# Rework of the closing RMS norm: first-half rows normalised inside the second FFN's down projection, last row split into column halves

A Trainium2 kernel in raw Bass, reviewed for correctness before it was run.

## The reference

~~~python
import jax, jax.numpy as jnp
from jax import lax
import numpy as np
D_MODEL = 1024
BATCH = 1
SEQ = 1024
DEPTH = 1
D_MIX = D_MODEL
C_CONV = D_MIX // 2
V_HEAD = 64
N_HEADS = (D_MIX - C_CONV) // V_HEAD
QK_NOPE = 64
QK_ROPE = 32
QK_HEAD = QK_NOPE + QK_ROPE
Q_LORA = D_MODEL // 4
KV_LORA = D_MODEL // 8
CONV_K = 31
CONV_PAD = CONV_K // 2
D_FF = 256 * ((8 * D_MODEL // 3 + 255) // 256)
N_MOD = 9
W_IN_COLS = 2 * C_CONV + Q_LORA + KV_LORA + QK_ROPE
ROPE_THETA = 10000.0
Q_BLOCK = 128
EPS = 1e-6
kernel_name = "hybrid_conv_mla_macaron_adaln_encoder"
def _rms(x):
    xf = x.astype(jnp.float32)
    return (xf * lax.rsqrt(jnp.mean(xf * xf, axis=-1, keepdims=True) + EPS)).astype(x.dtype)
def _layernorm(x, g, b):
    xf = x.astype(jnp.float32)
    mu = jnp.mean(xf, axis=-1, keepdims=True)
    var = jnp.mean(jnp.square(xf - mu), axis=-1, keepdims=True)
    return ((xf - mu) * lax.rsqrt(var + 1e-5)).astype(x.dtype) * g + b
def _modulate(x, shift, scale):
    return _rms(x) * (1 + scale[:, None, :]) + shift[:, None, :]
def _swiglu(x, w_gate, w_up, w_down):
    return (jax.nn.silu(x @ w_gate) * (x @ w_up)) @ w_down
def _rope(x, cos, sin):
    half = x.shape[-1] // 2
    x1, x2 = x[..., :half], x[..., half:]
    return jnp.concatenate([x1 * cos - x2 * sin, x2 * cos + x1 * sin], axis=-1)
def _attention(q, k, v):
    B, S, H, Dq = q.shape
    nb = S // Q_BLOCK
    qb = q.reshape(B, nb, Q_BLOCK, H, Dq).transpose(1, 0, 2, 3, 4)
    scale = Dq ** -0.5
    def one_block(qblk):
        s = jnp.einsum('bqhd,bkhd->bhqk', qblk, k, preferred_element_type=jnp.float32) * scale
        p = jax.nn.softmax(s, axis=-1).astype(v.dtype)
        return jnp.einsum('bhqk,bkhd->bqhd', p, v)
    o = lax.map(one_block, qb)
    return o.transpose(1, 0, 2, 3, 4).reshape(B, S, H * v.shape[-1])
def setup_inputs(seed: int = 0) -> dict:
    key = jax.random.key(seed)
    ks = jax.random.split(key, 24)
    def w(k, shape, fan_in):
        return jax.random.normal(k, shape, jnp.float32) * (fan_in ** -0.5)
    def gain(k, shape):
        return 1.0 + 0.01 * jax.random.normal(k, shape, jnp.float32)
    def bias(k, shape):
        return 0.01 * jax.random.normal(k, shape, jnp.float32)
    L = DEPTH
    return {
        "x": jax.random.normal(ks[0], (BATCH, SEQ, D_MODEL), jnp.float32),
        "c": jax.random.normal(ks[1], (BATCH, D_MODEL), jnp.float32),
        "positions": jnp.broadcast_to(jnp.arange(SEQ, dtype=jnp.int32), (BATCH, SEQ)),
        "w_ada": w(ks[2], (L, D_MODEL, N_MOD * D_MODEL), D_MODEL),
        "b_ada": bias(ks[3], (L, N_MOD * D_MODEL)),
        "ffn1_wg": w(ks[4], (L, D_MODEL, D_FF), D_MODEL),
        "ffn1_wu": w(ks[5], (L, D_MODEL, D_FF), D_MODEL),
        "ffn1_wd": w(ks[6], (L, D_FF, D_MODEL), D_FF),
        "w_in": w(ks[7], (L, D_MODEL, W_IN_COLS), D_MODEL),
        "g_q_lat": gain(ks[8], (L, Q_LORA)),
        "g_kv_lat": gain(ks[9], (L, KV_LORA)),
        "w_q_up": w(ks[10], (L, Q_LORA, N_HEADS * QK_HEAD), Q_LORA),
        "w_kv_up": w(ks[11], (L, KV_LORA, N_HEADS * (QK_NOPE + V_HEAD)), KV_LORA),
        "g_q_head": gain(ks[12], (L, QK_HEAD)),
        "g_k_head": gain(ks[13], (L, QK_HEAD)),
        "conv_w": w(ks[14], (L, CONV_K, 1, C_CONV), CONV_K),
        "conv_b": bias(ks[15], (L, C_CONV)),
        "g_conv_ln": gain(ks[16], (L, C_CONV)),
        "b_conv_ln": bias(ks[17], (L, C_CONV)),
        "w_out": w(ks[18], (L, D_MIX, D_MODEL), D_MIX),
        "ffn2_wg": w(ks[19], (L, D_MODEL, D_FF), D_MODEL),
        "ffn2_wu": w(ks[20], (L, D_MODEL, D_FF), D_MODEL),
        "ffn2_wd": w(ks[21], (L, D_FF, D_MODEL), D_FF),
        "g_final": gain(ks[22], (L, D_MODEL)),
    }
def reference(x, c, positions, w_ada, b_ada, ffn1_wg, ffn1_wu, ffn1_wd, w_in,
              g_q_lat, g_kv_lat, w_q_up, w_kv_up, g_q_head, g_k_head,
              conv_w, conv_b, g_conv_ln, b_conv_ln, w_out,
              ffn2_wg, ffn2_wu, ffn2_wd, g_final):
    B, S, _ = x.shape
    inv_freq = 1.0 / (ROPE_THETA ** (jnp.arange(0, QK_ROPE, 2, dtype=jnp.float32) / QK_ROPE))
    ang = positions.astype(jnp.float32)[..., None] * inv_freq
    cos = jnp.cos(ang)[:, :, None, :].astype(x.dtype)
    sin = jnp.sin(ang)[:, :, None, :].astype(x.dtype)
    sc = jax.nn.silu(c)
    h = x
    for i in range(DEPTH):
        mod = sc @ w_ada[i] + b_ada[i]
        (sh1, s1, g1, shm, smx, gm, sh2, s2, g2) = jnp.split(mod, N_MOD, axis=-1)
        h = h + 0.5 * g1[:, None, :] * _swiglu(_modulate(h, sh1, s1), ffn1_wg[i], ffn1_wu[i], ffn1_wd[i])
        n = _modulate(h, shm, smx)
        z = n @ w_in[i]
        o1 = 2 * C_CONV
        o2 = o1 + Q_LORA
        o3 = o2 + KV_LORA
        u, cq, ckv, kr = z[..., :o1], z[..., o1:o2], z[..., o2:o3], z[..., o3:]
        a = u[..., :C_CONV] * jax.nn.sigmoid(u[..., C_CONV:])
        a = lax.conv_general_dilated(a, conv_w[i], window_strides=(1,),
                                     padding=[(CONV_PAD, CONV_PAD)],
                                     dimension_numbers=('NWC', 'WIO', 'NWC'),
                                     feature_group_count=C_CONV) + conv_b[i]
        a = jax.nn.silu(_layernorm(a, g_conv_ln[i], b_conv_ln[i]))
        q = ((_rms(cq) * g_q_lat[i]) @ w_q_up[i]).reshape(B, S, N_HEADS, QK_HEAD)
        kv = ((_rms(ckv) * g_kv_lat[i]) @ w_kv_up[i]).reshape(B, S, N_HEADS, QK_NOPE + V_HEAD)
        k_nope, v = kv[..., :QK_NOPE], kv[..., QK_NOPE:]
        k_rope = jnp.broadcast_to(kr[:, :, None, :], (B, S, N_HEADS, QK_ROPE))
        k = jnp.concatenate([k_nope, k_rope], axis=-1)
        q = _rms(q) * g_q_head[i]
        k = _rms(k) * g_k_head[i]
        q = jnp.concatenate([q[..., :QK_NOPE], _rope(q[..., QK_NOPE:], cos, sin)], axis=-1)
        k = jnp.concatenate([k[..., :QK_NOPE], _rope(k[..., QK_NOPE:], cos, sin)], axis=-1)
        att = _attention(q, k, v)
        mix = jnp.concatenate([a, att], axis=-1) @ w_out[i]
        h = h + gm[:, None, :] * mix
        h = h + 0.5 * g2[:, None, :] * _swiglu(_modulate(h, sh2, s2), ffn2_wg[i], ffn2_wu[i], ffn2_wd[i])
        h = _rms(h) * g_final[i]
    return h
_drawn_inputs = setup_inputs
def setup_inputs(seed=0):
    import zlib
    import numpy as np
    out = dict(_drawn_inputs(seed))
    spreads = {}
    factors = {'b_ada': 4.855,
     'g_q_lat': 8.0,
     'g_kv_lat': 8.0,
     'g_q_head': 8.0,
     'g_k_head': 8.0,
     'conv_b': 8.0,
     'g_conv_ln': 8.0,
     'b_conv_ln': 8.0,
     'g_final': 5.628}
    for name, (base, spread) in spreads.items():
        noise = np.random.default_rng([zlib.crc32(name.encode()), seed]).standard_normal(out[name].shape)
        drawn = base * np.exp(spread * noise) if base else spread * noise
        out[name] = __import__('jax').numpy.asarray(drawn.astype(out[name].dtype))
    for name, factor in factors.items():
        out[name] = (out[name] * factor).astype(out[name].dtype)
    return out
~~~

## The kernel before

This version passed the check below.

Parts that the change does not touch are left out, as marked.

~~~python
from contextlib import ExitStack
import numpy as np
import concourse.bass as bass
from concourse import mybir
from concourse.alu_op_type import AluOpType as ALU
ACT = mybir.ActivationFunctionType
AX_X = mybir.AxisListType.X
F32 = mybir.dt.float32
F32R = mybir.dt.float32r
I32 = mybir.dt.int32
P = 128
HALF = 512
EPS = 1e-6
HI, LO = 0, 1
PASSES = ((HI, HI), (HI, LO), (LO, HI))
def build(nc, A, out):
    D = A["x"].shape[2]
    S = A["x"].shape[1]
    FF = A["ffn1_wg"].shape[2]
    KC = D // P
    NT = S // P
    NH = S // HALF
    THALF = NT // NH
    CPG = 2
    GROUPS = FF // (CPG * P)
    GW = CPG * P
    CH = A["conv_b"].shape[1]
    CONV_K = A["conv_w"].shape[1]
    QL, KVL = A["g_q_lat"].shape[1], A["g_kv_lat"].shape[1]
    QK = A["g_q_head"].shape[1]
    NHD = A["w_q_up"].shape[2] // QK
    VH = (D - CH) // NHD
    NOPE = A["w_kv_up"].shape[2] // NHD - VH
    ROPE = QK - NOPE
    W_IN_L = QL + KVL + ROPE
    N_MOD = A["w_ada"].shape[2] // D
# ... lines 37 to 45 left out
    CONV_PAD = CONV_K // 2
    INV_FREQ = [float(np.float32(1) / np.float32(np.float32(10000.0) ** np.float32(j / ROPE))) for j in range(0, ROPE, 2)]
    ROUND = 12582912.0
    TWO_PI = (6.28125, 0.0019354820251464844, 2 * np.pi - 6.28125 - 0.0019354820251464844)
    PI_IN = 3.1415925
    with ExitStack() as ctx:
        def sem(name):
            return ctx.enter_context(nc.semaphore(name))
        def region(size, *variants):
            made = []
            for v in variants:
                with ExitStack() as inner:
                    used = 0
                    for name, shape, dt in v:
                        used += int(np.prod(shape[1:])) * 4
                        made.append(inner.enter_context(nc.sbuf_tensor(name, shape, dt)))
                    assert used <= size, (v, used, size)
            ctx.enter_context(nc.sbuf_tensor(f"region_{made[0].name}", [P, size // 4], F32))
            return made
        def sb(name, shape, dt=F32):
            return ctx.enter_context(nc.sbuf_tensor(name, shape, dt))
        KB = 1024
        ident = sb("ident", [P, P])
        ones = sb("ones", [P, P])
        CC = CH // P
        V_BADA, V_C = 0, N_MOD * KC
        V_CB = V_C + KC
        V_LG, V_LB = V_CB + CC, V_CB + 2 * CC
        V_GQ, V_GKV = V_CB + 3 * CC, V_CB + 3 * CC + QL // P
        NV = V_GKV + KVL // P
# ... lines 76 to 83 left out
        NZ = W_IN_L // 2
        ACW = S + CONV_K + 1
        HC = KC // 2
        FORM = [P, 2, HC, HALF]
# ... lines 88 to 104 left out
        X = (xh, xl)
# ... lines 106 to 112 left out
        EX = (E0, E1)
# ... lines 114 to 122 left out
        CZ = (czh, czl)
# ... lines 124 to 128 left out
        BLOCK_KC = ((0, 1), (2, 3, 4), (5, 6, 7))
# ... lines 130 to 151 left out
        ps = ctx.enter_context(nc.psum_tensor("ps", [P, 8, HALF], F32))
        MISC = 7
# ... lines 154 to 170 left out
        h_dram = nc.dram_tensor("h_saved_rows", (P, NT, D), F32).ap()
# ... lines 172 to 191 left out
        class Count:
            def __init__(self, of, base=0):
                self.sem, self.base = of, base
            def __call__(self, n):
                return self.sem, self.base + n
        TAIL = 3
        P_OUTS = THALF * (2 + 1 + 2 + 2 + 3 + 2)
        FORMS_1, FIRST_1 = 14 * (GROUPS - 1), 2 * (GROUPS - 1)
        IN_GLU = {"g_in": 32, "u_in": 32, "gu_hi": 8, "gu_lo": 8, "gu_mm": 8, "silu": 8, "mul": 8}
        GATE_UP = ("g_in", "u_in", "gu_hi", "gu_lo", "gu_mm", "silu", "mul")
        IN_A_FFN = {"g_in": 16 * GROUPS, "u_in": 16 * GROUPS, "gu_hi": 4, "gu_lo": 4, "gu_mm": 4, "silu": 4, "mul": 4,
# ... lines 203 to 209 left out
        ffn_sem = {what: sem(f"ffn_{what}") for what in IN_A_FFN}
        def counts(sems, base):
            g = Sems()
            (g.g_in, g.u_in, g.gu_hi, g.gu_lo, g.gu_mm, g.silu, g.mul) = (Count(sems[w], base[w]) for w in GATE_UP)
            return g
        def ffn_sems(n):
# ... lines 216 to 226 left out
            g.r_in = of(*(f"r_in{i}" for i in range(6)))
            g.row_half, = of("row_half")
            g.hid = nc.dram_tensor(f"ffn{n}_hidden", (7, GROUPS, P, HALF), F32).ap()
            return g
        t_add, t_hi, t_lo, g1_in = sem("t_add"), sem("t_hi"), sem("t_lo"), sem("g1_in")
        ns = [Norm(0, ((4, 5, 6), (6, 4, 5, 7)), True), Norm(1, ((4, 5, 6, 7), (4, 5, 6)), False),
              Norm(2, ((2, 3, 7), (4, 5, 6)), True)]
        ns[0].aside = XS[:, NT - 1]
        ns[1].aside = base[:, 0:2].rearrange("p a b -> p (a b)")
        ns[2].aside = grow[:]
        FINAL = 3 * NT
        gfin = XS[:, THALF + 2]
        fs = [ffn_sems(0), ffn_sems(1)]
        fs[0].rows_in, fs[1].rows_in = 32, 48
        fs[0].tail, fs[0].more = TAIL, 0
        fs[1].tail, fs[1].more = TAIL + 2, 2
        U = counts(ffn_sem, IN_A_FFN)
        h_saved, h_back = sem("h_saved"), [sem(f"h_back{n}") for n in range(2)]
        small_in, lat_in = sem("small_in"), [sem("lat_in0"), sem("lat_in1")]
        up_in = [sem("wq_in"), sem("wkv_in")]
        pads, pos_ok, trig_ok, cw_ok = sem("pads"), sem("pos_ok"), sem("trig_ok"), sem("cw_ok")
        wl_hi, wl_lo, lat_mm, z_sq, z_rstd = (sem(n) for n in (
            "wl_hi", "wl_lo", "lat_mm", "z_sq", "z_rstd"))
        z_turned, z_hi, z_lo = sem("z_turned"), sem("z_hi"), sem("z_lo")
        up_scaled, up_hi, up_lo, up_mm, up_out = (sem(n) for n in ("up_scaled", "up_hi", "up_lo", "up_mm", "up_out"))
        qk_sq, kn_out, qk_sum_t, qk_sum, qk_mean, qk_rstd, rope = (sem(n) for n in (
            "qk_sq", "kn_out", "qk_sum_t", "qk_sum", "qk_mean", "qk_rstd", "rope"))
        grot_in, dve_step, cs_ok, tap0, rot_step = sem("grot_in"), sem("dve_step"), sem("cs_ok"), sem("tap0"), sem("rot_step")
        conv = sem("conv")
        prod_ok, conv_add = sem("prod_ok"), sem("conv_add")
        slot_q, slot_k, k_ones = sem("slot_q"), sem("slot_k"), sem("k_ones")
        qk_turned, qk_hi, qk_lo = sem("qk_turned"), sem("qk_hi"), sem("qk_lo")
        max_mm, s_max, m_row, m_ok = (sem(n) for n in ("max_mm", "s_max", "m_row", "m_ok"))
        s_mm, s_exp, pv_mm, pv_rec, pv_out = (sem(n) for n in ("s_mm", "s_exp", "pv_mm", "pv_rec", "pv_out"))
        v_ok, pv_copied = sem("v_ok"), sem("pv_copied")
        ln_mean, ln_mm, ln_act, ln_pool, ln_dve = (sem(n) for n in ("ln_mean", "ln_mm", "ln_act", "ln_pool", "ln_dve"))
        wo_in, wo_scaled, wo_hi, wo_lo = [sem("wo_in0"), sem("wo_in1")], sem("wo_scaled"), sem("wo_hi"), sem("wo_lo")
        mix_hi, mix_lo, mix_mm, mix_added = sem("mix_hi"), sem("mix_lo"), sem("mix_mm"), sem("mix_added")
        gfin_in, o_ok = sem("gfin_in"), sem("o_ok")
        def sp_load_gu(e, f, w, g):
            if not (isinstance(g, int) and g == 0):
                e.wait_ge(*f.gu_lo(g * (2 * CPG)))
            e.dma_start(rawg[:], w[0][:, :, bass.ds(g * GW, GW)]).then_inc(f.g_in.sem, 16)
            e.dma_start(rawu[:], w[1][:, :, bass.ds(g * GW, GW)]).then_inc(f.u_in.sem, 16)
        def act_hi_gu(e, f, g, c, gate_free, ms=(0, 1)):
            for m in ms:
                raw = (rawg, rawu)[m]
                e.wait_ge(*(f.g_in, f.u_in)[m](g * 16 + 16))
                if m == 0 and gate_free is not None:
                    e.wait_ge(*f.gu_mm(gate_free))
                e.activation(W1[:, c, m, HI], raw[:, :, c * P:(c + 1) * P], ACT.Copy).then_inc(f.gu_hi.sem, 1)
        def dve_lo_gu(e, f, g, c, m):
            raw = (rawg, rawu)[m]
# ... lines 280 to 283 left out
        STEPS = [(0, 0), (0, 1), (1, 0), (1, 1)]
        FIRST_STEPS = [(0, 0), (1, 0), (0, 1), (1, 1)]
# ... lines 286 to 325 left out
        PRODUCTS_OF = 7
        K_P1, K_P2, K_P3, K_P6, K_P7, K_P5, K_P4 = range(PRODUCTS_OF)
        RIGHT = (B11, B21, B22, T2, T3, T1, T4)
        Q11, Q12, Q21, Q22 = range(4)
        FIRST_M = 2
        LAST_M = 2 * GROUPS - 1
        ROW_M = FIRST_M + 7
        RING = 8
        OUTS = ("C11", "U2", "V", "C22", "W", "C12", "C21")
        QUARTERS = ("C11", "C22", "C12", "C21")
        STORED_FROM = {"C11": A11, "C12": S1_, "C21": A12, "C22": A22}
        QUARTER = {"C11": Q11, "C12": Q12, "C21": Q21, "C22": Q22}
# ... lines 338 to 373 left out
        def act_left_hi(e, f, M, k):
# ... lines 375 to 381 left out
            else:
                e.wait_ge(*f.gu_mm(3 if n < RING // 2 else 4))
            e.activation(ring[:, n % RING, HI], src, ACT.Copy).then_inc(f.w_hi.sem, 1)
        def dve_left_lo(e, f, M, k):
            src, _ = left_source(M, k)
# ... lines 387 to 391 left out
        LAST_READ = {K_P2: "C11", K_P6: "U2", K_P7: "V", K_P5: "W", K_P4: "C21", K_P3: "C12"}
        def pe_product(e, f, n, M, k):
            place = product(M, k) - 1
            e.wait_ge(*f.w_lo(place + 1))
            if M == FIRST_M:
# ... lines 397 to 400 left out
                elif k >= K_P6:
                    e.wait_ge(t_lo, n.t_forms + (2 * HC + 2 * (k - K_P6 + 1) if f is fs[0] else 4 * HC))
            elif k == K_P1:
                e.wait_ge(*f.w_first(M - FIRST_M))
# ... lines 405 to 487 left out
        HIDDEN_AT = {A11: HID[:, Q11], A12: HID[:, Q21], S1_: HID[:, Q12], S2_: base[:, 6], S4_: base[:, 7], S3_: base[:, 5],
                     A22: HID[:, Q22]}
        MADE_BY_SUM = {S3_: 1, S1_: 2, S2_: 3, S4_: 4}
        GATED_AS = {A11: "C11", A12: "C21", A22: "C22"}
# ... lines 492 to 498 left out
        DOWN_STEPS = 7 * GROUPS
# ... lines 500 to 517 left out
        def right_raw(n):
            j, g = divmod(n, GROUPS)
            return {J_P2: wd21, J_P3: wd22, J_P7: wd12}.get(j, wd11)(g)
        def ub(t):
            return xt[:, 1 + 2 * t]
        def wb(t):
# ... lines 524 to 561 left out
        def act_cut(e, f, n):
# ... lines 563 to 567 left out
            e.wait_ge(*left_loaded(f, n))
            e.activation(pair(f, n)[:, 0, HI], left_raw(n), ACT.Copy).then_inc(f.cut_hi.sem, 1)
            wait_right(e, f, n)
            e.activation(pair(f, n)[:, 1, HI], right_raw(n), ACT.Copy).then_inc(f.cut_hi.sem, 1)
        def dve_cut(e, f, n):
            for side, raw in enumerate((left_raw(n), right_raw(n))):
# ... lines 574 to 585 left out
        def dve_t4(e, f, g):
            e.wait_ge(*f.b_sum(t2_made(g)))
            e.tensor_tensor(wd11(g), wd21(g), wd11(g), ALU.subtract).then_inc(f.b_sum.sem, 1)
        def p_made(what, t):
            return P_ORDER_OF[what, t]
        def bank_of(j, t):
            return ps[:, THALF * (j % 2) + t]
        def act_p1(e, f, t):
            e.wait_ge(*f.step_mm(GROUPS))
            e.activation(ub(t), bank_of(J_P1, t), ACT.Copy).then_inc(f.p_first.sem, 1)
        def wait_product(e, f, j, t):
            if j == J_P4:
                e.wait_ge(*f.step_mm(DOWN_STEPS - f.tail + t + 1))
            else:
                e.wait_ge(*f.step_mm(GROUPS * (j + 1)))
        def dve_result(e, f, what, t):
# ... lines 602 to 608 left out
            elif what == "W":
                wait_product(e, f, J_P6, t)
                e.wait_ge(*f.p_out(p_made("Q", t)))
                ins = e.tensor_tensor(wb(t), bank_of(J_P6, t), wb(t), ALU.add)
            elif what == "U2":
                ins = e.tensor_tensor(ub(t), bank_of(J_P6, t), ub(t), ALU.add)
            elif what == "C12":
                wait_product(e, f, J_P3, t)
                e.wait_ge(*f.p_out(p_made("W", t)))
                ins = e.tensor_tensor(ob(t), bank_of(J_P3, t), wb(t), ALU.add)
            elif what == "C22":
                wait_product(e, f, J_P7, t)
                ins = e.tensor_tensor(wb(t), bank_of(J_P7, t), wb(t), ALU.add)
            elif what == "V":
                e.wait_ge(*f.p_out(p_made("U2", t)))
                ins = e.tensor_tensor(ub(t), bank_of(J_P7, t), ub(t), ALU.add)
            elif what == "C21":
                wait_product(e, f, J_P4, t)
                e.wait_ge(*f.p_out(p_made("V", t)))
                ins = e.tensor_tensor(ub(t), bank_of(J_P4, t), ub(t), ALU.add)
            else:
                place = {"C11": ob, "C12": ob, "C22": wb, "C21": ub}[what[:3]](t)
                h = int(what[2]) - 1
                cols = slice(h * HALF, (h + 1) * HALF)
                if what[3] == "*":
                    e.wait_ge(*f.p_out(p_made(what[:3], t)))
                    ins = e.tensor_tensor(place, place, grow[:, cols], ALU.mult)
                else:
                    e.wait_ge(*f.p_out(p_made(what[:3] + "*", t)))
                    tile = t if what[1] == "1" else THALF + t
                    if what in ("C11+", "C22+"):
                        e.wait_ge(x_in[tile], f.rows_in)
                    ins = e.tensor_tensor(H[:, tile, cols], H[:, tile, cols], place, ALU.add)
                    if what in ("C12+", "C21+"):
                        ins.then_inc(f.added.sem, 1)
                    return
            ins.then_inc(f.p_out.sem, 1)
        RESULTS_AT = {(J_P5, 3): (("C11", 0), ("C11", 1)), (J_P5, 4): (("C11", 2), ("C11", 3)), (J_P5, 5): (("C11*", 0), ("C11*", 1)),
                      (J_P5, 6): (("C11+", 0), ("C11+", 1)), (J_P5, 7): (("C11*", 2),), (J_P5, 8): (("C11*", 3),),
                      (J_P5, 9): (("C11+", 2),), (J_P5, 10): (("C11+", 3),),
                      (J_P6, 3): (("Q", 0),), (J_P6, 4): (("Q", 1),), (J_P6, 5): (("Q", 2),), (J_P6, 6): (("Q", 3),),
                      (J_P3, 3): (("W", 0), ("U2", 0)), (J_P3, 4): (("W", 1), ("U2", 1)), (J_P3, 5): (("W", 2), ("U2", 2)),
                      (J_P3, 6): (("W", 3), ("U2", 3)),
                      (J_P7, 3): (("C12", 0), ("C12", 1)), (J_P7, 4): (("C12", 2), ("C12", 3)), (J_P7, 5): (("C12*", 0), ("C12*", 1)),
                      (J_P7, 6): (("C12+", 0), ("C12+", 1)), (J_P7, 7): (("C12*", 2), ("C12*", 3)),
                      (J_P7, 8): (("C12+", 2), ("C12+", 3)),
                      (J_P4, 3): (("C22", 0), ("V", 0), ("C22", 1), ("V", 1)), (J_P4, 4): (("C22", 2), ("V", 2), ("C22", 3), ("V", 3)),
                      (J_P4, 5): (("C22*", 0), ("C22*", 1)), (J_P4, 6): (("C22+", 0), ("C22+", 1)),
                      (J_P4, 7): (("C22*", 2), ("C22*", 3)), (J_P4, 8): (("C22+", 2), ("C22+", 3))}
        P_ORDER = tuple(r for at_step in RESULTS_AT.values() for r in at_step if r[0][-1] != "+") + tuple(
            (w, t) for t in range(THALF) for w in ("C21", "C21*"))
        P_ORDER_OF = {r: n + 1 for n, r in enumerate(P_ORDER)}
        assert len(P_ORDER) == P_OUTS
        def act_down(e, f, after):
            for n in range(4, DOWN_STEPS):
# ... lines 664 to 666 left out
                after(*divmod(n, GROUPS))
        def dve_down(e, f, after):
            for n in range(3, DOWN_STEPS):
                j, g = divmod(n, GROUPS)
# ... lines 671 to 686 left out
        def down_bank_free(e, f, j, t):
# ... lines 688 to 697 left out
            else:
                e.wait_ge(*f.p_out(p_made({J_P6: "C11", J_P3: "Q", J_P7: "U2", J_P4: "C12"}[j], t)))
        def pe_step(e, f, n, t):
            j, g = divmod(n, GROUPS)
# ... lines 702 to 721 left out
        def act_square(e, n, t):
            aside = t >= THALF
            if aside and t > THALF:
                e.wait_ge(sumsq, n.tiles + t)
            e.activation(n.aside if aside else n.rows(t), H[:, t], ACT.Square, accum_out=stat[:, t:t + 1])\
                .then_inc(sumsq, 1)
        def act_scale_row(e, n, t):
            e.wait_ge(rms_inv, n.tiles + t + 1)
            e.activation(n.rows(t), H[:, t], ACT.Copy, scale=stat[:, 2 * NT + t:2 * NT + t + 1]).then_inc(scaled, 1)
        def act_norm(e, n, shift, scale, ready, before_unit, before_rows, before_second=None):
            for t in range(THALF):
                ready(t)
# ... lines 734 to 750 left out
        T_ORDER = (T1, T3, T2, T4)
# ... lines 752 to 764 left out
        def act_hi_t(e, n, p):
            for i, (to, src) in enumerate(zip(T_ORDER, t_source(n, p))):
                e.wait_ge(t_add, n.t_forms + 4 * p + i + 1)
                e.activation(to[:, HI, p], src, ACT.Copy).then_inc(t_hi, 1)
        def dve_lo_t(e, n, p):
            for i, (to, src) in enumerate(zip(T_ORDER, t_source(n, p))):
                e.wait_ge(t_hi, n.t_forms + 4 * p + i + 1)
                e.tensor_tensor(to[:, LO, p], src, to[:, HI, p].bitcast(F32), ALU.subtract).then_inc(t_lo, 1)
        BY_FORM = (2, 1, 0, 3)
        def act_hi_late(e, n, i):
            for p in (2, 3):
                e.wait_ge(t_add, n.t_forms + 4 * p + i + 1)
                e.activation(T_ORDER[i][:, HI, p], t_source(n, p)[i], ACT.Copy).then_inc(t_hi, 1)
        def dve_lo_late(e, n, place):
            i = BY_FORM[place]
            for a, p in enumerate((2, 3)):
                e.wait_ge(t_hi, n.t_forms + 2 * HC + 2 * place + a + 1)
                e.tensor_tensor(T_ORDER[i][:, LO, p], t_source(n, p)[i], T_ORDER[i][:, HI, p].bitcast(F32), ALU.subtract)\
                    .then_inc(t_lo, 1)
        def pool_rstd(e, base):
            for t in range(NT):
                e.wait_ge(sumsq, base + t + 1)
                e.tensor_scalar(stat[:, NT + t:NT + t + 1], stat[:, t:t + 1], 1.0 / D, EPS, ALU.mult, ALU.add)\
                    .then_inc(mean_sq, 1)
                e.wait_ge(mean_sq, base + t + 1)
                e.tensor_tensor(stat[:, 2 * NT + t:2 * NT + t + 1], stat[:, NT + t:NT + t + 1], mhalf[:, t:t + 1],
                                ALU.pow).then_inc(rms_inv, 1)
        def pe_turn_unit(e, n, u):
            h, i, kc = n.place(u)
            banks = n.banks[h]
            if i == 0:
                e.wait_ge(scaled, n.tiles + THALF * (h + 1))
            if i >= len(banks):
# ... lines 798 to 802 left out
        def modulated_at(n, u):
# ... lines 804 to 806 left out
            return base[:, kc] if h == 0 else t_source(n, i // 2)[1 + i % 2]
        def act_modulate(e, n, shift, scale, u):
            h, i, kc = n.place(u)
            e.wait_ge(turned, n.units + u + 1)
            if not n.forms and u >= 2:
                e.wait_ge(x_lo, n.units + u - 1)
            e.activation(modulated_at(n, u), ps[:, n.banks[h][i % len(n.banks[h])]], ACT.Identity,
                         bias=modc[:, shift * KC + kc:shift * KC + kc + 1],
                         scale=modc[:, scale * KC + kc:scale * KC + kc + 1]).then_inc(modulated, 1)
        def dve_cut_x(e, n, units):
            for u in units:
# ... lines 818 to 846 left out
        BLOCKS = len(BLOCK_KC)
        FIRST_SMALL = 16 * 7
        REST_BANK = 3
        def acc_of(st):
            return ada_raw[:, st % 2, 0:2 * P * len(BLOCK_KC[st])]
        def dve_block_step(e, st, c):
# ... lines 853 to 864 left out
            if n == BLOCKS * KC - 1:
                ins.then_inc(ada_step, 2 * KC)
            else:
                ins.then_inc(first_step, 1)
        def pe_block_sum(e, st):
            if st < BLOCKS - 1:
# ... lines 871 to 882 left out
        def dve_block_column(e, st):
# ... lines 884 to 890 left out
            if st < BLOCKS - 1:
                ins.then_inc(first_col, 1)
            else:
                ins.then_inc(mod_ok, 2)
        def pe_gate1_half(e, h):
            if h == 0:
# ... lines 897 to 914 left out
        def dve_gate1_row(e, h):
            e.wait_ge(acc_used, 2 * G1 + h - 1)
            half = grow[:, h * HALF:(h + 1) * HALF]
            e.tensor_tensor(half, ps[:, MISC], half, ALU.add).then_inc(col_half, 1)
        def dve_row_diag(e, v, row=grow):
            e.tensor_tensor(row[:].rearrange("p (k j) -> p k j", k=KC), ident[:].unsqueeze(1).broadcast_to([P, KC, P]),
                            modc[:, v * KC:(v + 1) * KC].unsqueeze(2).broadcast_to([P, KC, P]), ALU.mult).then_inc(row_src, 1)
        ROW_BANKS = (MISC, 4)
        def pe_row(e, r, row=grow):
            e.wait_ge(row_src, r + 1)
            for h in range(2):
                mm = e.matmul(ps[:, ROW_BANKS[h]], ones[:], row[:, h * HALF:(h + 1) * HALF], start=True, stop=True)
            mm.then_inc(row_mm, 1)
        def dve_row_copy(e, r, row=grow):
            e.wait_ge(row_mm, r + 1)
            for h in range(2):
# ... lines 931 to 990 left out
        LAST_STORES = {4: (A22,), 6: (S3_, S1_), 7: (S2_, A12), 8: (S4_,)}
# ... lines 992 to 1321 left out
        NU = 2 * NH
        TURNS = NHD // 2
        AUG = QK + 1
# ... lines 1325 to 1418 left out
        FIRST_HEAD = (0, 2, 1, 3)
        FIRST_BANKS = (3, 2, MISC, 6)
# ... lines 1421 to 1449 left out
        LATE = NT - 3
# ... lines 1451 to 1494 left out
        CT = TURNS - 1
        TT = (CONV_K - 1) // CT
        PRODUCTS = ((2, 1, 2, 1), (0, 1, 2, 1))
# ... lines 1498 to 1515 left out
        DTT = 4
        DT = CONV_K - DTT * CT
# ... lines 1518 to 1548 left out
        def act_ln_square(e, c):
            e.wait_ge(ln_mean, 2 * CC)
            e.activation(squares[c], cv[:, c], ACT.Square).then_inc(ln_act, 1)
        def pe_ln_var(e):
            e.wait_ge(ln_pool, 6)
# ... lines 1554 to 1557 left out
        def dve_ln_var(e):
            e.wait_ge(ln_mm, 3)
            e.tensor_reduce(stat[:, 0:NT], ps[:, 0:2].rearrange("p b (t c) -> p (b t) c", c=P), AX_X, ALU.add).then_inc(ln_dve, 1)
            e.wait_ge(ln_dve, 1)
            e.tensor_scalar(stat[:, 0:NT], stat[:, 0:NT], 1.0 / CH, 1e-5, ALU.mult, ALU.add).then_inc(ln_dve, 1)
        def pe_ln_rstd(e):
            e.wait_ge(ln_pool, 7)
# ... lines 1565 to 1572 left out
        def act_ln_swish(e, h):
            tok = slice(h * HALF, (h + 1) * HALF)
            for c in range(CC):
                e.wait_ge(ln_dve, 3 + c)
                e.activation(cv[:, c, tok], cv[:, c, tok], ACT.Silu, bias=vect[:, V_LB + c:V_LB + c + 1],
                             scale=vect[:, V_LG + c:V_LG + c + 1]).then_inc(ln_act, 1)
        WO_HI_AT = {(1, 3): (0,), (2, 0): (1,), (2, 2): (2,), (3, 0): (3,), (3, 1): (4,), (3, 2): (5,)}
        WO_LO_AT = {(1, 3): (0,), (2, 0): (1,), (2, 2): (2,), (3, 0): (3,), (3, 1): (4,), (3, 2): (5,)}
# ... lines 1581 to 1583 left out
        def act_wo_hi(e, c):
# ... lines 1585 to 1589 left out
            if c == 7:
                e.wait_ge(pv_mm, 2 * NHD)
            e.activation(wo[:, c, HI], wor[:, c % 2], ACT.Copy).then_inc(wo_hi, 1)
        def dve_wo_lo(e, c):
            e.wait_ge(wo_hi, c + 1)
# ... lines 1595 to 1609 left out
        MB = 3
        block = ctx.enter_context(nc.Block())
        @block.sync
        def _(e):
# ... lines 1614 to 1649 left out
            def save_new_rows(tiles):
                for t in tiles:
                    e.wait_ge(*fs[0].added(t + 1))
                    e.dma_start(h_dram[:, t], H[:, t]).then_inc(h_saved, 16)
            save_new_rows(range(THALF))
# ... lines 1655 to 1683 left out
                    e.wait_ge(mix_added, 2 * t + 2)
                    e.dma_start(h_dram[:, t], H[:, t]).then_inc(h_saved, 16)
            save_rows(range(NT - 2))
            e.wait_ge(mix_lo, 2 * NT)
            e.dma_start(rawu[:], ffn_w[1][1][:, :, 0:GW]).then_inc(f.u_in.sem, 16)
            save_rows(range(NT - 2, NT))
            sp_ffn(e, f, ffn_w[1], h_dram)
            def final_row(n):
                if n == 6 * GROUPS:
                    e.wait_ge(*f.cut_lo(2 * 5 * GROUPS))
                    e.dma_start(gfin, A["g_final"].broadcast_to([P, D])).then_inc(gfin_in, 16)
            sp_down(e, f, ffn_w[1], h_dram, final_row)
            for t in range(NT):
                e.wait_ge(o_ok, t + 1)
                e.dma_start(out_d[:, t], H[:, t]).then_inc(final_out, 16)
            e.wait_ge(final_out, 16 * NT)
        @block.gpsimd
        def _(e):
            e.memset(gains[:], 1.0)
            e.memset(vec[:], 0.0).then_inc(consts, 1)
            e.memset(ident[:], 0.0).then_inc(consts, 1)
            e.wait_ge(consts, 2)
            e.affine_select(out=ident[:], in_=ident[:], compare_op=ALU.not_equal, fill=1.0, base=0,
                            pattern=[[-1, P]], channel_multiplier=1).then_inc(consts, 1)
            e.memset(ones[:], 1.0).then_inc(consts, 1)
            e.memset(mhalf[:], -0.5).then_inc(consts, 1)
            e.wait_ge(consts, 5)
            pool_rstd(e, ns[0].tiles)
# ... lines 1712 to 1724 left out
            e.wait_ge(z_rstd, 1)
            e.tensor_tensor(zstat[:, 4 * NT:6 * NT], zstat[:, 2 * NT:4 * NT], mhalf[:], ALU.pow).then_inc(z_rstd, 1)
            pool_first_slots(e)
            pool_late_inv_rms(e, 1, 2, NT)
# ... lines 1729 to 1744 left out
            for c in range(3):
                pool_wo_scale(e, c)
            e.wait_ge(ln_act, CC)
            pool_pair_sums(e, ((squares[0], squares[0], squares[1]), (squares[2], squares[2], squares[3]),
                               (pp[:, 0], squares[0], squares[2])), 3)
            pool_wo_scale(e, 3)
            e.wait_ge(ln_dve, 2)
            e.tensor_tensor(stat[:, NT:2 * NT], stat[:, 0:NT], mhalf[:, 0:NT], ALU.pow).then_inc(ln_pool, 1)
            for c in range(4, KC):
                pool_wo_scale(e, c)
            pool_rstd(e, ns[2].tiles)
            pool_ffn(e, fs[1], ns[2])
            pool_rstd(e, FINAL)
        @block.scalar
        def _(e):
            e.wait_ge(consts, 1)
            rows = ((A["conv_b"], V_CB, CC), (A["g_conv_ln"], V_LG, CC), (A["b_conv_ln"], V_LB, CC), (A["g_q_lat"], V_GQ, QL // P),
                    (A["g_kv_lat"], V_GKV, KVL // P))
            for a, to, n in rows:
                e.dma_start(vec[to:to + n, :], a.rearrange("a (r q) -> (a r) q", q=P)).then_inc(small_in, 16)
            for m, g in enumerate(("g_q_head", "g_k_head")):
                e.dma_start(gains[0:NOPE, m:m + 1], A[g][:, 0:NOPE].rearrange("a d -> d a")).then_inc(small_in, 16)
            e.wait_ge(vec_ok, 2)
            e.activation(silu_c[:], vect[:, V_C:V_C + KC], ACT.Silu).then_inc(silu_ok, 1)
            f, n = fs[0], ns[0]
# ... lines 1770 to 1778 left out
            def row_ready(t):
                e.wait_ge(*f.added(t + 1))
                act_square(e, n, t)
            def mixer_starts(j, g):
# ... lines 1783 to 1821 left out
            for b in range(2):
                sigmoid(b)
                e.wait_ge(lat_in[b], 16)
                e.activation(wl[:, HI, :, b * NZ:(b + 1) * NZ], (lata, latb)[b][:], ACT.Copy).then_inc(wl_hi, 1)
            sigmoid(2)
            e.wait_ge(trig_ok, 1)
# ... lines 1828 to 1832 left out
            for t in range(NT):
# ... lines 1834 to 1840 left out
                if t >= 1:
                    e.wait_ge(z_sq, 2 * t)
                e.activation(tmp[:, 0, 0:QL], b[:, 0:QL], ACT.Square, accum_out=zstat[:, t:t + 1]).then_inc(z_sq, 1)
                e.activation(tmp[:, 1, 0:KVL], b[:, QL:QL + KVL], ACT.Square, accum_out=zstat[:, NT + t:NT + t + 1])\
                    .then_inc(z_sq, 1)
            e.wait_ge(z_sq, 2 * NT)
            sigmoid(4)
            for v in range(6):
                e.wait_ge(z_turned, v + 1)
                c, h = divmod(v, 2)
                e.activation(CZ[HI][:, c, h * HALF:(h + 1) * HALF], ps[:, 4 + v % 3], ACT.Copy).then_inc(z_hi, 1)
            sigmoid(5)
            e.wait_ge(up_scaled, QL // P)
            e.activation(wq[:, HI], wqr[:, :, 0:NHD * QK], ACT.Copy).then_inc(up_hi, 1)
            e.wait_ge(up_scaled, QL // P + 1)
            e.activation(wkv[:, HI], wkr, ACT.Copy).then_inc(up_hi, 1)
            sigmoid(6)
            sigmoid(7)
            e.wait_ge(z_rstd, 2)
            e.wait_ge(*U.mul(8))
            for t in range(NT):
                e.wait_ge(up_mm, t + 1)
                b = 4 * (t % 2)
                if t == NT - 1:
# ... lines 1865 to 1867 left out
                    e.activation(sl[:, 0:NHD * QK].rearrange("p (b n) -> p b n", b=2), ps[:, b:b + 2, 0:NHD // 2 * QK], ACT.Square,
                                 scale=zstat[:, 4 * NT + t:4 * NT + t + 1]).then_inc(qk_sq, 1)
                    e.activation(sl[:, NHD * QK:NHD * (QK + NOPE)].rearrange("p (h d) -> p h d", d=NOPE), kv[:, :, 0:NOPE], ACT.Square,
                                 scale=zstat[:, 5 * NT + t:5 * NT + t + 1]).then_inc(qk_sq, 1)
                e.activation(qn[:, t].rearrange("p (b h) d -> p b (h d)", b=2), ps[:, b:b + 2, 0:NHD // 2 * QK], ACT.Copy,
                             scale=zstat[:, 4 * NT + t:4 * NT + t + 1]).then_inc(up_out, 1)
                kv = ps[:, b + 2:b + 4].rearrange("p b (h d) -> p (b h) d", d=NOPE + VH)
                e.activation(kn[:, t], kv[:, :, 0:NOPE], ACT.Copy, scale=zstat[:, 5 * NT + t:5 * NT + t + 1]).then_inc(kn_out, 1)
                e.activation(vn[:, t], kv[:, :, NOPE:NOPE + VH], ACT.Copy, scale=zstat[:, 5 * NT + t:5 * NT + t + 1])\
                    .then_inc(up_out, 1)
                if t < NT - 1:
# ... lines 1879 to 1882 left out
                    sl = sq[:, t % 2]
                    e.activation(sl[:, 0:NHD * QK], qn[:, t].rearrange("p h d -> p (h d)"), ACT.Square).then_inc(qk_sq, 1)
                    e.activation(sl[:, NHD * QK:NHD * (QK + NOPE)], kn[:, t].rearrange("p h d -> p (h d)"), ACT.Square)\
                        .then_inc(qk_sq, 1)
            for u in range(4):
                act_head_unit(e, 0, 0, u, True)
                if u == 1:
                    e.activation(stat[:, 3 * NT:3 * NT + 1], ones[:, 0:1], ACT.Exp)
            e.activation(qkT[QK:AUG, :, 1, HI], ones[QK:AUG, 0:1].unsqueeze(2).broadcast_to([1, 2, S]), ACT.Copy).then_inc(k_ones, 1)
            for n in products(0, 0, 1):
                act_prod(e, 0, n, True)
# ... lines 1894 to 1931 left out
            def rows_saved():
                act_silu(e, f, 0)
                e.wait_ge(*f.gu_lo(2 * CPG))
                e.wait_ge(h_saved, 2 * 16 * NT)
            act_norm(e, n, SH2, S2, lambda t: e.wait_ge(mix_added, 2 * t + 2), weights_between,
                     lambda: e.wait_ge(mix_mm, 2 * NT), rows_saved)
            act_ffn(e, f, n)
            def final_square(t):
                e.wait_ge(*f.added(t + 1))
                if t >= 2:
                    e.wait_ge(sumsq, FINAL + t - 1)
                e.activation(XS[:, THALF + t % 2], H[:, t], ACT.Square, accum_out=stat[:, t:t + 1]).then_inc(sumsq, 1)
            def final_starts(j, g):
                if (j, g) == (J_P7, 8):
                    final_square(0)
                    final_square(1)
                elif (j, g) == (J_P7, 10):
                    final_square(2)
                elif (j, g) == (J_P4, 0):
                    final_square(3)
            act_down(e, f, final_starts)
            for t in range(THALF, NT):
                final_square(t)
        @block.vector
        def _(e):
            e.wait_ge(vec_tr, 1)
            e.tensor_copy(vect[:, 0:V_CB], ps[:, MISC, 0:V_CB]).then_inc(vec_ok, 2)
            e.wait_ge(vec_ok, 2)
            scale_cols = vect[:, S1 * KC:(S1 + 1) * KC]
            e.tensor_scalar(scale_cols, scale_cols, 1.0, None, ALU.add).then_inc(vec_ok, 1)
            e.wait_ge(vec_ok, 3)
            e.wait_ge(silu_ok, 1)
            f, n = fs[0], ns[0]
            dve_start(e, f, n)
            dve_ffn(e, f, n)
# ... lines 1967 to 1987 left out
            k = [0]
            def link(ins):
                k[0] += 1
                ins.then_inc(dve_step, 1)
                e.wait_ge(dve_step, k[0])
            def glu(s):
# ... lines 1994 to 2010 left out
            RH = ROPE // 2
# ... lines 2012 to 2190 left out
                    e.tensor_tensor(dst, ps[:, 4 + (2 * t + h) % MB], dst, ALU.add).then_inc(mix_added, 1)
                    if (t, h) == (NT - 1, 0):
                        for m in range(2):
                            dve_lo_gu(e, fs[1], 0, 0, m)
            f, n = fs[1], ns[2]
            dve_cut_x(e, n, range(KC))
            for m in range(2):
                dve_lo_gu(e, f, 0, 1, m)
            dve_ffn(e, f, n)
            def final(t):
                e.wait_ge(rms_inv, FINAL + t + 1)
                e.scalar_tensor_tensor(out=H[:, t], in0=H[:, t], scalar=stat[:, 2 * NT + t:2 * NT + t + 1], in1=gfin,
                                       op0=ALU.mult, op1=ALU.mult).then_inc(o_ok, 1)
            dve_down(e, f, lambda j, g: None)
            e.wait_ge(gfin_in, 16)
            for t in range(THALF):
                final(t)
            for t in range(THALF):
                for what in ("C21", "C21*", "C21+"):
                    dve_result(e, f, what, t)
                if t >= 1:
                    final(THALF + t - 1)
            final(NT - 1)
        @block.tensor
        def _(e):
            e.wait_ge(consts, 5)
            e.wait_ge(vec_in, 16 * 2)
            e.transpose(ps[:, MISC, 0:V_CB], vec[0:V_CB], ident[0:V_CB, 0:V_CB]).then_inc(vec_tr, 1)
            e.wait_ge(small_in, FIRST_SMALL)
            e.transpose(ps[:, REST_BANK, 0:NV], vec[0:NV], ident[0:NV, 0:NV]).then_inc(vec_tr, 1)
            e.wait_ge(vec_ok, 2)
            f, n = fs[0], ns[0]
            pe_start(e, f, n)
            pe_ffn(e, f, n)
            n = ns[1]
            def turn_after_step(j, g):
                if j == J_P4 and g >= 3:
                    if g - 3 < THALF:
                        e.wait_ge(*f.p_out(p_made("V", g - 3)))
                    pe_turn_unit(e, n, g - 3)
            def turn_after_tile(t):
                if t < THALF - 1:
                    pe_turn_unit(e, n, KC - THALF + 1 + t)
            def last_rows_read(bank):
                e.wait_ge(*fs[0].p_out(p_made("C21", bank)))
            pe_down(e, f, turn_after_step, turn_after_tile)
            def small_turns():
# ... lines 2238 to 2353 left out
_INS = ["x", "c", "positions", "w_ada", "b_ada", "ffn1_wg", "ffn1_wu", "ffn1_wd", "w_in", "g_q_lat", "g_kv_lat",
        "w_q_up", "w_kv_up", "g_q_head", "g_k_head", "conv_w", "conv_b", "g_conv_ln", "b_conv_ln", "w_out",
        "ffn2_wg", "ffn2_wu", "ffn2_wd", "g_final"]
def kernel(**inputs):
# ... lines 2358 to 2361 left out
    for name in _INS:
        a = np.ascontiguousarray(inputs[name])
        arrays[f"in_{name}"] = a
        A[name] = nc.dram_tensor(f"in_{name}", a.shape, mybir.dt.from_np(a.dtype), kind="ExternalInput").ap()
    out = nc.dram_tensor("out", inputs["x"].shape, F32, kind="ExternalOutput").ap()
# ... lines 2367 to 2370 left out
~~~

## The change

The change shortens the end of the kernel. Rows 0 to 3 get their final RMS scaling inside the down-projection loop, once their residual sums are complete, instead of after it. The last row tile is handled in two column halves: its right half is squared and multiplied by the gain early, and the V part of its left half is added before the last product arrives. What remains for the last row tile after the last matmul is a half-row multiply and add, a half-row square, one mean and reciprocal root and two half-row scalings on two engines, followed by two half-row stores.

~~~diff
--- before.py
+++ after.py
@@ -235,8 +235,10 @@
         ns[1].aside = base[:, 0:2].rearrange("p a b -> p (a b)")
         ns[2].aside = grow[:]
         FINAL = 3 * NT
         gfin = XS[:, THALF + 2]
+        LAST_TILE = NT - 1
+        TAIL_SUM, TAIL_MEAN = slice(3 * NT + 1, 3 * NT + 2), slice(3 * NT + 2, 3 * NT + 3)
         fs = [ffn_sems(0), ffn_sems(1)]
         fs[0].rows_in, fs[1].rows_in = 32, 48
         fs[0].tail, fs[0].more = TAIL, 0
         fs[1].tail, fs[1].more = TAIL + 2, 2
@@ -261,9 +263,13 @@
         v_ok, pv_copied = sem("v_ok"), sem("pv_copied")
         ln_mean, ln_mm, ln_act, ln_pool, ln_dve = (sem(n) for n in ("ln_mean", "ln_mm", "ln_act", "ln_pool", "ln_dve"))
         wo_in, wo_scaled, wo_hi, wo_lo = [sem("wo_in0"), sem("wo_in1")], sem("wo_scaled"), sem("wo_hi"), sem("wo_lo")
         mix_hi, mix_lo, mix_mm, mix_added = sem("mix_hi"), sem("mix_lo"), sem("mix_mm"), sem("mix_added")
-        gfin_in, o_ok = sem("gfin_in"), sem("o_ok")
+        gfin_in, tail_dve, tail_act, tail_pool = sem("gfin_in"), sem("tail_dve"), sem("tail_act"), sem("tail_pool")
+        TAIL_SQUARE, TAIL_HALF = 1, 2
+        TAIL_MEAN_OK = 1
+        TAIL_READY, TAIL_SCALED, TAIL_GAINED, TAIL_AHEAD, TAIL_LAST = 5, 6, 7, 8, 11
+        ROW_OUT = {THALF: 9, THALF + 1: 10, THALF + 2: 12, THALF + 3: 13}
         def sp_load_gu(e, f, w, g):
             if not (isinstance(g, int) and g == 0):
                 e.wait_ge(*f.gu_lo(g * (2 * CPG)))
             e.dma_start(rawg[:], w[0][:, :, bass.ds(g * GW, GW)]).then_inc(f.g_in.sem, 16)
@@ -640,8 +646,10 @@
                         e.wait_ge(x_in[tile], f.rows_in)
                     ins = e.tensor_tensor(H[:, tile, cols], H[:, tile, cols], place, ALU.add)
                     if what in ("C12+", "C21+"):
                         ins.then_inc(f.added.sem, 1)
+                    elif f is fs[1] and what == "C22+" and tile == LAST_TILE:
+                        ins.then_inc(tail_dve, 1)
                     return
             ins.then_inc(f.p_out.sem, 1)
         RESULTS_AT = {(J_P5, 3): (("C11", 0), ("C11", 1)), (J_P5, 4): (("C11", 2), ("C11", 3)), (J_P5, 5): (("C11*", 0), ("C11*", 1)),
                       (J_P5, 6): (("C11+", 0), ("C11+", 1)), (J_P5, 7): (("C11*", 2),), (J_P5, 8): (("C11*", 3),),
@@ -780,10 +788,10 @@
             for a, p in enumerate((2, 3)):
                 e.wait_ge(t_hi, n.t_forms + 2 * HC + 2 * place + a + 1)
                 e.tensor_tensor(T_ORDER[i][:, LO, p], t_source(n, p)[i], T_ORDER[i][:, HI, p].bitcast(F32), ALU.subtract)\
                     .then_inc(t_lo, 1)
-        def pool_rstd(e, base):
-            for t in range(NT):
+        def pool_rstd(e, base, tiles=range(NT)):
+            for t in tiles:
                 e.wait_ge(sumsq, base + t + 1)
                 e.tensor_scalar(stat[:, NT + t:NT + t + 1], stat[:, t:t + 1], 1.0 / D, EPS, ALU.mult, ALU.add)\
                     .then_inc(mean_sq, 1)
                 e.wait_ge(mean_sq, base + t + 1)
@@ -1692,12 +1700,19 @@
                 if n == 6 * GROUPS:
                     e.wait_ge(*f.cut_lo(2 * 5 * GROUPS))
                     e.dma_start(gfin, A["g_final"].broadcast_to([P, D])).then_inc(gfin_in, 16)
             sp_down(e, f, ffn_w[1], h_dram, final_row)
-            for t in range(NT):
-                e.wait_ge(o_ok, t + 1)
+            for t in range(THALF):
+                e.wait_ge(tail_dve, t + 1)
                 e.dma_start(out_d[:, t], H[:, t]).then_inc(final_out, 16)
-            e.wait_ge(final_out, 16 * NT)
+            for t in range(THALF, LAST_TILE):
+                e.wait_ge(tail_dve, ROW_OUT[t])
+                e.dma_start(out_d[:, t], H[:, t]).then_inc(final_out, 16)
+            e.wait_ge(tail_act, TAIL_HALF)
+            e.dma_start(out_d[:, LAST_TILE, HALF:D], H[:, LAST_TILE, HALF:D]).then_inc(final_out, 16)
+            e.wait_ge(tail_dve, ROW_OUT[LAST_TILE])
+            e.dma_start(out_d[:, LAST_TILE, 0:HALF], H[:, LAST_TILE, 0:HALF]).then_inc(final_out, 16)
+            e.wait_ge(final_out, 16 * (NT + 1))
         @block.gpsimd
         def _(e):
             e.memset(gains[:], 1.0)
             e.memset(vec[:], 0.0).then_inc(consts, 1)
@@ -1753,9 +1768,19 @@
             for c in range(4, KC):
                 pool_wo_scale(e, c)
             pool_rstd(e, ns[2].tiles)
             pool_ffn(e, fs[1], ns[2])
-            pool_rstd(e, FINAL)
+            pool_rstd(e, FINAL, range(THALF))
+            e.wait_ge(tail_act, TAIL_SQUARE)
+            e.tensor_scalar(stat[:, TAIL_MEAN], stat[:, TAIL_SUM], 1.0 / D, EPS, ALU.mult, ALU.add).then_inc(tail_pool, 1)
+            pool_rstd(e, FINAL, range(THALF, LAST_TILE))
+            e.wait_ge(sumsq, FINAL + NT)
+            e.wait_ge(tail_pool, TAIL_MEAN_OK)
+            e.tensor_scalar(stat[:, NT + LAST_TILE:2 * NT], stat[:, LAST_TILE:NT], 1.0 / D, stat[:, TAIL_MEAN], ALU.mult, ALU.add)\
+                .then_inc(mean_sq, 1)
+            e.wait_ge(mean_sq, FINAL + NT)
+            e.tensor_tensor(stat[:, 2 * NT + LAST_TILE:3 * NT], stat[:, NT + LAST_TILE:2 * NT], mhalf[:, LAST_TILE:NT], ALU.pow)\
+                .then_inc(rms_inv, 1)
         @block.scalar
         def _(e):
             e.wait_ge(consts, 1)
             rows = ((A["conv_b"], V_CB, CC), (A["g_conv_ln"], V_LG, CC), (A["b_conv_ln"], V_LB, CC), (A["g_q_lat"], V_GQ, QL // P),
@@ -1949,10 +1974,22 @@
                     final_square(2)
                 elif (j, g) == (J_P4, 0):
                     final_square(3)
             act_down(e, f, final_starts)
-            for t in range(THALF, NT):
-                final_square(t)
+            e.wait_ge(tail_dve, TAIL_READY)
+            e.wait_ge(sumsq, FINAL + THALF)
+            e.activation(XS[:, THALF + 1, HALF:D], H[:, LAST_TILE, HALF:D], ACT.Square, accum_out=stat[:, TAIL_SUM]).then_inc(tail_act, 1)
+            final_square(THALF)
+            e.wait_ge(tail_act, TAIL_SQUARE)
+            final_square(THALF + 1)
+            final_square(THALF + 2)
+            e.wait_ge(*f.added(NT))
+            e.wait_ge(sumsq, FINAL + NT - 2)
+            e.activation(XS[:, THALF + 1, 0:HALF], H[:, LAST_TILE, 0:HALF], ACT.Square, accum_out=stat[:, LAST_TILE:NT]).then_inc(sumsq, 1)
+            e.wait_ge(tail_dve, TAIL_GAINED)
+            e.wait_ge(rms_inv, FINAL + NT)
+            e.activation(H[:, LAST_TILE, HALF:D], H[:, LAST_TILE, HALF:D], ACT.Copy, scale=stat[:, 2 * NT + LAST_TILE:3 * NT])\
+                .then_inc(tail_act, 1)
         @block.vector
         def _(e):
             e.wait_ge(vec_tr, 1)
             e.tensor_copy(vect[:, 0:V_CB], ps[:, MISC, 0:V_CB]).then_inc(vec_ok, 2)
@@ -2199,19 +2236,44 @@
             dve_ffn(e, f, n)
             def final(t):
                 e.wait_ge(rms_inv, FINAL + t + 1)
                 e.scalar_tensor_tensor(out=H[:, t], in0=H[:, t], scalar=stat[:, 2 * NT + t:2 * NT + t + 1], in1=gfin,
-                                       op0=ALU.mult, op1=ALU.mult).then_inc(o_ok, 1)
-            dve_down(e, f, lambda j, g: None)
-            e.wait_ge(gfin_in, 16)
-            for t in range(THALF):
-                final(t)
-            for t in range(THALF):
+                                       op0=ALU.mult, op1=ALU.mult).then_inc(tail_dve, 1)
+            def first_final(j, g):
+                step = (j - J_P7) * GROUPS + g - (GROUPS - 1)
+                if 0 <= step < THALF:
+                    if step == 0:
+                        e.wait_ge(gfin_in, 16)
+                    final(step)
+            dve_down(e, f, first_final)
+            tail = H[:, LAST_TILE, 0:HALF]
+            def tail_ahead():
+                t = THALF - 1
+                e.wait_ge(*f.p_out(p_made("V", t)))
+                e.tensor_tensor(ub(t), ub(t), grow[:, 0:HALF], ALU.mult).then_inc(tail_dve, 1)
+                e.wait_ge(tail_act, TAIL_SQUARE)
+                e.tensor_tensor(H[:, LAST_TILE, HALF:D], H[:, LAST_TILE, HALF:D], gfin[:, HALF:D], ALU.mult).then_inc(tail_dve, 1)
+                e.wait_ge(tail_dve, TAIL_SCALED)
+                e.tensor_tensor(tail, tail, ub(t), ALU.add).then_inc(tail_dve, 1)
+            def tail_rest():
+                t = THALF - 1
+                wait_product(e, f, J_P4, t)
+                e.wait_ge(tail_dve, TAIL_AHEAD)
+                e.tensor_tensor(ub(t), bank_of(J_P4, t), grow[:, 0:HALF], ALU.mult).then_inc(tail_dve, 1)
+                e.wait_ge(tail_dve, TAIL_LAST)
+                e.tensor_tensor(tail, tail, ub(t), ALU.add).then_inc(f.added.sem, 1)
+            for t in range(THALF - 1):
                 for what in ("C21", "C21*", "C21+"):
                     dve_result(e, f, what, t)
-                if t >= 1:
+                if t == 0:
+                    tail_ahead()
+                else:
                     final(THALF + t - 1)
-            final(NT - 1)
+            tail_rest()
+            final(LAST_TILE - 1)
+            e.wait_ge(rms_inv, FINAL + NT)
+            e.scalar_tensor_tensor(out=tail, in0=tail, scalar=stat[:, 2 * NT + LAST_TILE:3 * NT], in1=gfin[:, 0:HALF],
+                                   op0=ALU.mult, op1=ALU.mult).then_inc(tail_dve, 1)
         @block.tensor
         def _(e):
             e.wait_ge(consts, 5)
             e.wait_ge(vec_in, 16 * 2)
~~~

## The check

The check is the build for the chip, then a run in the instruction-level simulator with its race detector on. The run must end, and the outputs must be finite and agree with the reference within bounds. The ways it can end:

A. it passes
B. a data race: two accesses to the same memory (SBUF, PSUM or DRAM) that nothing orders, a PSUM bank conflict among them
C. a semaphore race: a wait that different increments can meet, or an increment or clear that is not ordered with a wait and can change what the wait sees
D. deadlock or hang: instructions wait on each other for ever, whether the build finds the cycle, the simulator stops, or the run times out
E. NaN or inf turns up in an output or on the way
F. wrong values: finite, but they differ from the reference by more than the check allows
G. a read of memory that was never written or still holds another tile's data, or an access out of bounds
H. the build refuses the kernel: no space, an operand or instruction that the hardware rules do not allow, or a check of the builder such as low-precision accumulation
I. the chip stops the program with an error

## The review, before the run

Sizes: NT = 8, THALF = 4, GROUPS = 11, DOWN_STEPS = 77, LAST_TILE = 7, FINAL = 24.

**`tail_dve` (only VectorE increments it).**
- `first_final` gives step 0 at (J_P7, 10) and steps 1 to 3 at (J_P4, 0..2). This holds because J_P4 comes directly after J_P7, as the bank parity and result order suggest. Counts 1 to 4 result.
- `C22+` for tile 7, at (J_P4, 8), makes 5 = TAIL_READY.
- `tail_ahead` makes 6, 7 and 8, matching TAIL_SCALED, TAIL_GAINED and TAIL_AHEAD.
- `final(4)` makes 9 and `final(5)` makes 10. The product multiply in `tail_rest` makes 11 = TAIL_LAST. `final(6)` makes 12 and the last half row 13.
- These agree with `ROW_OUT`.

**Other counts.**
- `f.added` gets four from C12+, three from C21+ and one from `tail_rest`, so `added(NT)` is met.
- `sumsq`, `mean_sq` and `rms_inv` each advance 4 + 3 + 1.
- `tail_act` reaches 2 and `tail_pool` reaches 1.
- Stores number 4 + 3 + 2 = 9, matching `16 * (NT + 1)`.
- `p_out` no longer counts C21 and C21* of tile 3. Those are the last two places of `P_ORDER`, and no remaining wait shown in the second FFN needs them.

**H[:, 7].**
- ScalarE reads the right half after count 5. VectorE overwrites it only after `e.wait_ge(tail_act, TAIL_SQUARE)`. ScalarE scales it after TAIL_GAINED and `rms_inv` 32. SP stores it after `tail_act` 2.
- The left half is touched only by VectorE until `added(NT)`. Its reload was already waited for in `C22+`. The final scaling follows the square through `sumsq` and `rms_inv`.
- The two halves are disjoint bytes, so the early right-half store does not meet the left-half write.

**ub(3).** Scaling waits for V(3). The add waits for 6, the overwrite for 8 and the second add for 11. The Trainium skill's VectorE page says program order alone does not protect a same-engine read after write; each such pair here has a wait.

**Scratch XS[:, 5].** The early half square waits for square 3 (`FINAL + THALF`). `final_square(5)` waits for `tail_act` 1. The late half square waits for `FINAL + NT - 2`, which covers square 5. XS[:, 4] keeps the old two-deep rule.

**PSUM.** `tail_rest` reads bank 3 after `step_mm` 77 − 5 + 4 = 76, when the last tile's product is done. There is no bank conflict.

**Deadlock.**
- `final(0)` now stalls VectorE at step 65. It needs Pool to have left `pool_ffn`, ScalarE's squares issued at (J_P7, 8), and the gain row.
- ScalarE needs only C12+ from steps 6 and 8, already issued. `final(3)` at step 68 needs the square issued after ScalarE's cut 66.
- Pool's hidden sums should feed cuts no later than step 65.
- SP issues the gain load at its step 66, with an explicit wait for only 55 cut steps. A hang would need SP to be waiting there for cut 66 or later. The explicit wait for 55 cut steps does not ask for cut 66.
- After the loop, `tail_ahead` needs ScalarE's half square, which needs count 5 and square 3 (`FINAL + THALF`). `added(NT)` needs `final(5)`, whose square comes earlier on ScalarE. No cycle.

**Numerics.** Adding V·g and then P4·g equals (V+P4)·g up to rounding. The mean is `sum_left/D + (sum_right/D + EPS)`. The right half is squared before its gain is applied. The gain columns match each half.

**Pool.** TAIL_MEAN is read only after `tail_pool`. The GPSIMD page's warning that consecutive Pool instructions do not synchronise the cores is respected.

**Shapes.** TAIL_SUM and TAIL_MEAN are columns 25 and 26 of `stat`, whose declaration is not shown. Column 24 was already used by the dummy Exp, so a width of 4·NT is likely. The immediate plus [P, 1] scalar pair is an ordinary `tensor_scalar`.

**Least trusted place:** the new `e.wait_ge(gfin_in, 16)` and `rms_inv` wait inside `dve_down`, because SP's and Pool's positions there depend on omitted lines. The width of `stat` comes second.

A 0.87, B 0.04, C 0.01, D 0.04, E 0.005, F 0.015, G 0.01, H 0.01, I 0.00.

Forecast: A

## The result

The version passed the check. It also gave the right result on a Trainium2 chip.

## Which parts matter

Each of these was run through the same check:

- the change without its part at lines 1757 to 1757 (from `pool_rstd(e, FINAL)`) of the kernel before: gave wrong values ("output 0 (1, 1024, 1024): relative error 1.726e-01 (under 2e-2 is asked for); farthest at (0, 990, 842): -73.54779052734375 for -47.36041259765625")

## Why

**The last row's mean square.** ScalarE now writes the two half sums of tile 7 to two columns. The right half goes to `stat[:, TAIL_SUM]` and the left half to `stat[:, LAST_TILE:NT]`. Pool joins them: `TAIL_MEAN` holds right/D + EPS, and the second `tensor_scalar` computes left/D plus that column. EPS enters once.

The run with a part left out bears on this place. With the old `pool_rstd(e, FINAL)` in place, every `sumsq` count is still reached, so nothing hangs. Tile 7's mean then comes from `stat[:, 7]` alone, the left half. That run gave wrong values, with -73.55 where -47.36 was due. The ratio is about 1.553, which fits a left half holding 1/1.553² ≈ 41% of the row's square sum. This reading is inferred: the mapping of row 990 to a tile is not shown.

Pool's first step increments `tail_pool`, not `mean_sq`. Had it raised `mean_sq`, every later wait on that semaphore in the final norm could have been met one increment early (not run).

**The `tail_dve` counts.** One counter carries 13 events, all from VectorE in program order:
- `final(0)` to `final(3)` give 1 to 4, and `C22+` of tile 7 gives 5.
- `tail_ahead` gives 6, 7 and 8.
- `final(4)` and `final(5)` give 9 and 10.
- The product multiply in `tail_rest` gives 11, `final(6)` 12, and the last half row 13.

`ROW_OUT` and the `TAIL_` constants match. The guard `f is fs[1]` matters: without it the first FFN would add one, and every later wait could be met one event early (not run).

**The right half of H[:, 7].** `C22+` finishes columns HALF to D. ScalarE squares them after `e.wait_ge(tail_dve, TAIL_READY)`. VectorE applies the gain only after `e.wait_ge(tail_act, TAIL_SQUARE)`, and ScalarE scales after `TAIL_GAINED` and `rms_inv`. SP stores after `TAIL_HALF`. Without the wait on `TAIL_SQUARE`, the square could read values already multiplied by the gain (not run).

**The left half and `ub(3)`.** V·g is added first, then P4·g, which equals the old (V + P4)·g up to rounding. Each read of `ub(3)` or overwrite of it has its wait: V's place in `p_out`, then 6, 8 and 11. The late square waits for `f.added(NT)`, which only the last add in `tail_rest` completes.

**Scratch row XS[:, 5].** Five squares use it in turn: squares 1 and 3, the right half, square 5 and the left half. Square 3 keeps the old `sumsq` wait. The waits that cover the last three are `sumsq` FINAL + THALF, then `tail_act` 1, then `sumsq` FINAL + NT − 2. The last count is 30, which covers squares 0 to 5.

**Waits moved into the loop.** `first_final` makes VectorE wait inside `dve_down` for `gfin_in` and `rms_inv`. The C12+ adds that the squares of tiles 0 to 3 need come earlier in `RESULTS_AT`, at (J_P7, 6) and (J_P7, 8). The square of tile 3 sits at (J_P4, 0) on ScalarE, and `final(3)` at (J_P4, 2) on VectorE. Whether SP and Pool arrive in time rests partly on left-out lines; the run ended, so no cycle arose.

**Not settled.** Only one part was left out in a run. Which of the other waits are strictly needed is argued from the code alone. How much time the change saves is not shown.

## On a chip

The version also gave the right result on a Trainium2 chip, so nothing observed is left open for this case. One chip run does not prove every ordering: the Trainium skill's VectorE page reports stale same-engine reads where no semaphore stands between two operations, and the code waits between the dependent steps on `ub(3)`.

## The review in hindsight

The forecast was right. The step that the run bears on is the numerics line: "The mean is `sum_left/D + (sum_right/D + EPS)`." The run without Pool's new part gave wrong values, which fits tile 7 losing its right half. The count of `tail_dve` from 1 to 13 and the `XS[:, 5]` chain closed the likeliest ordering faults with numbers.

The doubt over `gfin_in` and `rms_inv` inside `dve_down` was rightly named as the least certain place, since it depended on omitted lines. It did not turn into a hang.

One argument is loose. The review credits the `tail_pool` wait with respecting the warning about Pool cores. Here each Pool instruction reads and writes columns of the same partitions, so no core reads what another core wrote. The wait simply orders a read after a write.

## What to carry to other kernels

When a reduction is split into partial sums, follow each partial to the one place that joins them, and check that the constant term enters once. A consumer that still reads a single partial can meet every semaphore count and end normally with wrong values, as the run with the old `pool_rstd(e, FINAL)` did. When one counter carries many events, all from one engine, list them in program order and compare each wait with the list.
